# A change to a kernel

A Trainium2 kernel in raw Bass. Each change is traced through the code before it is run; then its result is given, and at the end why.

## The inputs

From the reference program:

~~~python
D_MODEL = 1024
BATCH = 1
SEQ = 256
DEPTH = 1
N_DIFF_HEADS = 8
DIFF_HEAD_DIM = 64
DIFF_V_DIM = 2 * DIFF_HEAD_DIM
DIFF_WIDTH = N_DIFF_HEADS * DIFF_V_DIM
POOL_WINDOWS = (2, 4, 8, 16)
N_POOL_GROUPS = len(POOL_WINDOWS)
POOL_GROUP_DIM = 128
POOL_WIDTH = N_POOL_GROUPS * POOL_GROUP_DIM
N_BRANCHES = 2
IN_COLS = 3 * DIFF_WIDTH + POOL_WIDTH + N_BRANCHES * D_MODEL
ROPE_THETA = 500000.0
ROT_DIM = DIFF_HEAD_DIM // 4
Q_BLOCK = 128
N_EXPERTS = 32
TOP_K = 4
D_FF_EXPERT = D_MODEL
SWIGLU_ALPHA = 1.702
SWIGLU_LIMIT = 7.0
NORM_EPS = 1e-6
SUBLN_EPS = 1e-5
N_MOD = 6
NEG_BIG = -1e30
kernel_name = "hybrid_diffattn_pool_moe_block"
_drawn_inputs = setup_inputs
def setup_inputs(seed: int = 0) -> dict:
    key = jax.random.key(seed)
    ks = jax.random.split(key, 26)
    L, D, E, F = DEPTH, D_MODEL, N_EXPERTS, D_FF_EXPERT
    def nrm(k, shape, s):
        return jax.random.normal(k, shape, jnp.float32) * s
    x = nrm(ks[0], (BATCH, SEQ, D), 1.0)
    c = nrm(ks[1], (BATCH, D), 1.0)
    positions = (jax.random.randint(ks[2], (BATCH, 1), 0, 1024) + jnp.arange(SEQ)[None, :]).astype(jnp.int32)
    return {
        "x": x,
        "c": c,
        "positions": positions,
        "w_ada": nrm(ks[3], (L, D, N_MOD * D), D ** -0.5),
        "b_ada": nrm(ks[4], (L, N_MOD * D), 0.01),
        "g_pre_mix": 1.0 + nrm(ks[5], (L, D), 0.05),
        "w_in": nrm(ks[6], (L, D, IN_COLS), D ** -0.5),
        "lambda_q1": nrm(ks[7], (L, DIFF_HEAD_DIM), 0.1),
        "lambda_k1": nrm(ks[8], (L, DIFF_HEAD_DIM), 0.1),
        "lambda_q2": nrm(ks[9], (L, DIFF_HEAD_DIM), 0.1),
        "lambda_k2": nrm(ks[10], (L, DIFF_HEAD_DIM), 0.1),
        "g_subln": 1.0 + nrm(ks[11], (L, DIFF_V_DIM), 0.05),
        "w_pool": nrm(ks[12], (L, N_POOL_GROUPS, POOL_GROUP_DIM, POOL_GROUP_DIM), POOL_GROUP_DIM ** -0.5),
        "pool_scale": 1.0 + nrm(ks[13], (L, POOL_WIDTH), 0.1),
        "w_proj_a": nrm(ks[14], (L, DIFF_WIDTH, D), DIFF_WIDTH ** -0.5),
        "w_proj_b": nrm(ks[15], (L, POOL_WIDTH, D), POOL_WIDTH ** -0.5),
        "w_out": nrm(ks[16], (L, D, D), D ** -0.5),
        "g_post_mix": 1.0 + nrm(ks[17], (L, D), 0.05),
        "g_pre_ffn": 1.0 + nrm(ks[18], (L, D), 0.05),
        "w_router": nrm(ks[19], (L, D, E), D ** -0.5),
        "b_router": nrm(ks[20], (L, E), 0.01),
        "w_exp1": nrm(ks[21], (L, E, D, 2 * F), D ** -0.5),
        "b_exp1": nrm(ks[22], (L, E, 2 * F), 0.01),
        "w_exp2": nrm(ks[23], (L, E, F, D), F ** -0.5),
        "b_exp2": nrm(ks[24], (L, E, D), 0.01),
        "g_post_ffn": 1.0 + nrm(ks[25], (L, D), 0.05),
    }
def setup_inputs(seed=0):
    import zlib
    import numpy as np
    out = dict(_drawn_inputs(seed))
    spreads = {}
    factors = {'lambda_k1': 64.832,
     'lambda_q2': 3.535,
     'lambda_k2': 12.501,
     'b_router': 3.191,
     'b_exp1': 8.0,
     'b_exp2': 8.0,
     'lambda_q1': 18.384}
    for name, (base, spread) in spreads.items():
        noise = np.random.default_rng([zlib.crc32(name.encode()), seed]).standard_normal(out[name].shape)
        drawn = base * np.exp(spread * noise) if base else spread * noise
        out[name] = __import__('jax').numpy.asarray(drawn.astype(out[name].dtype))
    for name, factor in factors.items():
        out[name] = (out[name] * factor).astype(out[name].dtype)
    return out
~~~

## The kernel

This version passes the check below. Parts that the changes do not touch are left out, as marked.

~~~python
from contextlib import ExitStack
import numpy as np
import concourse.bass as bass
from concourse import mybir
F32 = mybir.dt.float32
I32 = mybir.dt.int32
F32R = mybir.dt.float32r
BF16 = mybir.dt.bfloat16
ALU = mybir.AluOpType
ACT = mybir.ActivationFunctionType
AX = mybir.AxisListType
P = 128
D = 1024
T = 256
NT = T // P
KD = D // P
# ... lines 17 to 25 left out
E = 32
# ... lines 27 to 33 left out
LAM_INIT = 0.2
SCALE = DH ** -0.5
BIG = 1e30
IN_COLS = 3 * D + POOL_W + 2 * D
# ... lines 38 to 43 stand in the diff
RAW_SLOTS = 3
SLOT = KD * COLS
C_IDENT = 0
C_MASK = C_IDENT + P
# ... lines 48 to 60 left out
def pool_bands():
    s, q = np.arange(T)[:, None], np.arange(T)[None, :]
# ... lines 63 to 65 left out
        for tt in range(NT):
# ... lines 67 to 77 left out
W1_CHUNKS = 4
W2_CHUNKS = 2
CH = W1_CHUNKS + W2_CHUNKS
KH = KD // 2
HALF_CHUNK = KH * COLS
HI_RING, LO_RING = 4, 3
HALVES = 2 * CH
PARTS = 3
# ... lines 86 to 100 left out
def turn_parts():
    rest, parts = 2 * np.pi, []
    for bits in (10, 10, 24):
        scale = 2.0 ** (bits - 1 - np.floor(np.log2(rest)))
# ... lines 105 to 108 left out
def block_kernel(nc, A, out):
    w_ada, w_in = A["w_ada"][0], A["w_in"][0]
    w1, w2 = A["w_exp1"][0], A["w_exp2"][0]
    with ExitStack() as ctx:
        def sb(name, shape, dt=F32):
            return ctx.enter_context(nc.sbuf_tensor(name, shape, dt))
        def sem(name):
            return ctx.enter_context(nc.semaphore(name))
        ring = sb("ring", [P, NSLOT, SLOT])
        x = sb("x", [P, NT, D])
        consts = sb("consts", [P, C_COLS])
        gt = sb("gt", [P, 2, D])
        ones = sb("ones", [P, P])
        st = sb("st", [P, 16])
        root = sb("root", [P, 3, NT * H])
        b1p = sb("b1p", [PARTS * E, 2 * FF], BF16)
        pick = sb("pick", [PARTS * E, E, P], BF16)
        pick1 = sb("pick1", [PARTS * E, E])
        ident_b = sb("ident_b", [P, P], BF16)
# ... lines 128 to 136 stand in the diff
        def pre(name, shape, dt=F32):
            return before.enter_context(nc.sbuf_tensor(name, shape, dt))
        with ExitStack() as before:
            hT = pre("hT", [P, KD, T])
            qk = pre("qk", [P, NT, 2 * D])
            qkT = pre("qkT", [P, 2 * H, T])
            v = pre("v", [P, NT, D])
            u = pre("u", [P, NT, POOL_W])
            gates = pre("gates", [P, NT, 2 * D])
# ... lines 146 to 152 left out
            pos_i = pre("pos_i", [P, NT], I32)
# ... lines 154 to 156 left out
            junk = pre("junk", [P, D])
# ... lines 158 to 161 left out
            sm = pre("sm", [P, 2, 2, T])
            out_ss = pre("out_ss", [P, 2 * NT])
            nbias = pre("nbias", [P, 2, 2])
            rsum = pre("rsum", [P, 2, 2])
            rinv = pre("rinv", [P, 2, 2])
            attT = pre("attT", [P, 2, NT, P])
# ... lines 168 to 185 stand in the diff
        xe_lo = sb("xe_lo", [P, KD, SLOTS], F32R)
        act_t = sb("act_t", [P, FF])
        aT_hi = sb("aT_hi", [P, FB, SLOTS], F32R)
        aT_lo = sb("aT_lo", [P, FB, SLOTS], F32R)
# ... lines 190 to 197 stand in the diff
        def bank(b):
            return ps[b - 4][:, :] if b >= 4 else ps_s[b // 2][:, b % 2, :]
        qk_flat = qk[:, :, :].rearrange("p a b -> p (a b)")
        xn = qk_flat[:, 0:NT * D].rearrange("p (a b) -> p a b", a=NT)
        o = xn
        mixed = xn
        mg = qk_flat[:, NT * D:2 * NT * D].rearrange("p (a b) -> p a b", a=NT)
# ... lines 205 to 207 left out
        squares = qkT_flat[:, 0:2 * NT * COLS].rearrange("p (a b) -> p a b", a=2 * NT)
        oT = qkT[:, 0:KD, :]
        g_flat = gates[:, :, :].rearrange("p a b -> p (a b)")
        dT = g_flat[:, 0:NG * T].rearrange("p (g t) -> p g t", g=NG)
        b1raw = v[:, :, :].rearrange("p a b -> p (a b)")[0:PARTS * E, :]
# ... lines 213 to 219 stand in the diff
        ident = consts[:, C_IDENT:C_IDENT + P]
        def raw_chunk(j):
            return ring[:, j % RAW_SLOTS, :]
        chunk_loaded = [sem(f"chunk{j}_loaded") for j in range(CH)]
# ... lines 224 to 246 left out
        b2_loaded = sem("b2_loaded")
# ... lines 248 to 279 left out
        h2_part1 = sem("h2_part1")
        h2_ready = sem("h2_ready")
        logits_done = sem("logits_done")
        mask_ready = sem("mask_ready")
        ex_ready = sem("ex_ready")
        comb_ready = sem("comb_ready")
        comb_turned = sem("comb_turned")
# ... lines 287 to 292 stand in the diff
        hi_ready = sem("hi_ready")
        lo_ready = sem("lo_ready")
        l1_used = sem("l1_used")
# ... lines 296 to 301 left out
        gathered = sem("gathered")
        xe_hi_ready = sem("xe_hi_ready")
        xe_lo_ready = sem("xe_lo_ready")
# ... lines 305 to 311 stand in the diff
        prel_ready = sem("prel_ready")
        y_ready = sem("y_ready")
        g_act_ready = sem("g_act_ready")
# ... lines 315 to 318 left out
        def _(sp):
            def source(kind, b):
                if kind == "ada":
                    return w_ada[:, b * COLS:(b + 1) * COLS].rearrange("(k p) n -> p k n", p=P)
                if kind == "in":
                    return w_in[:, b * COLS:(b + 1) * COLS].rearrange("(k p) n -> p k n", p=P)
                if kind == "pa":
                    return A["w_proj_a"][0][:, b * COLS:(b + 1) * COLS].rearrange("(k p) n -> p k n", p=P)
                if kind == "pb":
                    return A["w_proj_b"][0].rearrange("(k p) n -> p k n", p=P)
                return A["w_out"][0][:, b * COLS:(b + 1) * COLS].rearrange("(k p) n -> p k n", p=P)
            def wait_used(n):
                kind, b = CHUNKS[n]
                if kind == "ada" and b in ADA_COLS:
                    sp.wait_ge(mod_done, b + 1)
                elif kind == "in" and b < Z_EARLY:
                    sp.wait_ge(z_done, NT * (b + 1))
                elif (kind, b) in FILL_CHUNKS:
                    sp.wait_ge(fill_done, FILL_LAST[(kind, b)] + 1)
                elif kind == "pa":
                    sp.wait_ge(proj_a_done, NT * (b + 1))
                elif kind == "pb":
                    sp.wait_ge(proj_b_done, 2 * NT)
                else:
                    sp.wait_ge(out_done, NT + b + 1)
            def load_expert(e, j):
# ... lines 345 to 348 left out
                sp.dma_start(raw_chunk(j).rearrange("p (k n) -> p k n", n=COLS), src.rearrange("a (k p) n -> p (a k) n", p=P)).then_inc(chunk_loaded[j], 16)
# ... lines 350 to 357 left out
            ):
                sp.dma_start(dst, src).then_inc(rows_loaded, 16)
            def load(n):
# ... lines 361 to 365 left out
                sp.dma_start(dst, source(kind, b)).then_inc(slot_loaded[n % NSLOT], 16)
            load(0)
            for tt in range(NT):
                sp.dma_start(x[:, tt, :], A["x"][0, tt * P:(tt + 1) * P, :]).then_inc(x_loaded, 16)
# ... lines 370 to 373 left out
            for part in range(PARTS):
                sp.dma_start(b1raw[part * E:(part + 1) * E, :], A["b_exp1"][0]).then_inc(b1_loaded, 16)
            for dst, src in (
                (lams[:, 0, :], A["lambda_q1"].broadcast_to((P, DH))),
                (lams[:, 1, :], A["lambda_k1"].broadcast_to((P, DH))),
                (lams[:, 2, :], A["lambda_q2"].broadcast_to((P, DH))),
                (lams[:, 3, :], A["lambda_k2"].broadcast_to((P, DH))),
            ):
                sp.dma_start(dst, src).then_inc(head_loaded, 16)
            for dst, src in (
                (gt[:, 0, :], A["b_ada"][:, 2 * D:3 * D].broadcast_to((P, D))),
                (gt[:, 1, :], A["b_ada"][:, 5 * D:6 * D].broadcast_to((P, D))),
                (br[:, :], A["b_router"].broadcast_to((P, E))),
# ... lines 387 to 389 left out
            ):
                sp.dma_start(dst, src).then_inc(vec_loaded, 16)
            for n in range(6, NPRE):
                load(n)
            for j in range(CH):
                if j < RAW_SLOTS:
                    wait_used(NPRE - NSLOT + j)
                else:
# ... lines 398 to 404 stand in the diff
                    sp.wait_ge(lo_ready, n * HALVES + 2 * (CH + j - RAW_SLOTS + 1))
                    load_expert(e, j)
            for tt in range(NT):
                sp.wait_ge(y_ready, tt + 1)
                sp.dma_start(out[0, tt * P:(tt + 1) * P, :], y_sb[:, tt, :]).then_inc(stored, 16)
            sp.wait_ge(stored, 16 * NT)
        @block.tensor
        def _(pe):
# ... lines 413 to 416 left out
            def turn(src, done, group, b):
                for kk in range(2):
                    for tt in range(NT):
                        at = kk * T + tt * P
                        last = nc.tensor.transpose(bank(b)[:, at:at + P],
                                                   src[:, tt, (2 * group + kk) * P:(2 * group + kk + 1) * P], ident)
                last.then_inc(done, 1)
            def product(dst, lhs, rhs, k_tiles):
                for k in range(k_tiles):
                    last = nc.tensor.matmul(dst, lhs(k), rhs(k), start=(k == 0), stop=(k == k_tiles - 1))
                return last
# ... lines 428 to 430 left out
            nc.tensor.transpose(bank(0)[:, 0:R_ALL], rows[:, :], ident[0:R_ALL, 0:R_ALL]).then_inc(rows_turned, 1)
# ... lines 432 to 529 left out
            for i in range(2 * NT):
                half, tt = i // NT, i % NT
                product(bank(4 + i), lambda g: yT[:, g, tt * P:(tt + 1) * P],
                        lambda g: chunk(n, NG)[:, g, half * COLS:(half + 1) * COLS], NG).then_inc(proj_b_done, 1)
# ... lines 534 to 537 left out
            for i in range(2 * NT):
# ... lines 539 to 541 left out
                product(bank(i), lambda k: hT[:, k, tt * P:(tt + 1) * P], lambda k: chunk(m)[:, k, :],
# ... lines 543 to 546 left out
            for j in range(4):
                pe.wait_ge(h2T_ready, 2 * (j + 1))
                for tt in range(NT):
                    for kk in range(2):
                        k = 2 * j + kk
                        last = nc.tensor.transpose(bank(j)[:, (tt * 2 + kk) * P:(tt * 2 + kk + 1) * P],
                                                   hT[:, k, tt * P:(tt + 1) * P], ident)
                last.then_inc(h2_back, 1)
            for tt in range(NT):
                last = product(bank(4)[:, tt * E:(tt + 1) * E], lambda k: hT[:, k, tt * P:(tt + 1) * P],
                               lambda k: wr[:, k, :], KD)
            last.then_inc(logits_done, 1)
            pe.wait_ge(mask_ready, 1)
# ... lines 560 to 579 stand in the diff
                    k = half * KH + kk
                    for part in range(PARTS):
                        for tt in range(NT):
                            last = nc.tensor.matmul(bank(6 + half)[:, kk * SLOTS:(kk + 1) * SLOTS],
                                                    hp[:, part, tt, k * P:(k + 1) * P], onehot[:, tt, :],
                                                    start=(part == 0 and tt == 0), stop=(part == PARTS - 1 and tt == NT - 1))
                last.then_inc(gathered, 1)
            def chunk_product(j, n, hi, lo, e):
                dst = bank(4 + j % 2)[:, :]
                if j < W1_CHUNKS:
                    nc.tensor.matmul(dst, pick[:, bass.ds(e, 1), :].rearrange("p a t -> p (a t)"),
                                     b1p[:, j * COLS:(j + 1) * COLS], start=True, stop=False)
                for half in range(2):
                    unit = 2 * j + half
                    pe.wait_ge(lo_ready, n * HALVES + (unit + 1))
                    if half and j == W1_CHUNKS:
                        pe.wait_ge(aT_hi_ready, n * 2 + 2)
                        pe.wait_ge(aT_lo_ready, n * 2 + 2)
                    for kk in range(KH):
                        k = half * KH + kk
                        w_h = w_hi[:, unit % HI_RING, kk * COLS:(kk + 1) * COLS]
                        w_l = w_lo[:, unit % LO_RING, kk * COLS:(kk + 1) * COLS]
                        nc.tensor.matmul(dst, hi[:, k, :], w_h, start=(k == 0 and j >= W1_CHUNKS), stop=False)
                        nc.tensor.matmul(dst, hi[:, k, :], w_l, start=False, stop=False)
                        last = nc.tensor.matmul(dst, lo[:, k, :], w_h, start=False, stop=(k == KD - 1))
                    last.then_inc(half_done, 1)
            def turn_activations(j, n):
                pe.wait_ge(a_ready, n * W1_CHUNKS + (j + 1))
                for f in range(2 * j, 2 * j + 2):
                    last = nc.tensor.transpose(bank(6 + j // 2)[:, (f % 4) * SLOTS:(f % 4 + 1) * SLOTS],
                                               act_t[:, f * P:(f + 1) * P], ident)
                if j % 2:
                    last.then_inc(a_turned, 1)
# ... lines 613 to 643 stand in the diff
                        for part in range(PARTS):
                            for tt in range(NT):
                                last = nc.tensor.matmul(bank(7)[:, T:T + 1], onehot[:, tt, :], cp[:, tt, part, bass.ds(e, 1)],
                                                        start=(part == 0 and tt == 0),
                                                        stop=(part == PARTS - 1 and tt == NT - 1))
                        last.then_inc(sel_turned, 1)
                    if j >= 1:
                        if j == 3:
                            pe.wait_ge(sel_ready, n + 2)
                        turn_activations(j - 1, n)
                if ahead:
                    pe.wait_ge(aT_hi_ready, n * 2 + 1)
                    pe.wait_ge(aT_lo_ready, n * 2 + 1)
                    gather(n + 2, 0)
                turn_activations(3, n)
                for j in range(W1_CHUNKS, CH):
                    pe.wait_ge(l1_used, n * W1_CHUNKS + (j - 1))
                    if j == W1_CHUNKS:
                        pe.wait_ge(aT_hi_ready, n * 2 + 1)
                        pe.wait_ge(aT_lo_ready, n * 2 + 1)
                    chunk_product(j, n, aT_hi, aT_lo, e)
                    if ahead and j == W1_CHUNKS:
                        gather(n + 2, 1)
# ... lines 667 to 673 stand in the diff
        def _(act):
            def copy(dst, src):
                return nc.scalar.activation(dst, src, ACT.Copy)
# ... lines 677 to 680 left out
            for i in range(Z_EARLY * NT):
# ... lines 682 to 687 left out
                dst = (qk[:, tt, b * COLS:(b + 1) * COLS] if b < 4 else
                       v[:, tt, (b - 4) * COLS:(b - 3) * COLS] if b < 6 else u[:, tt, :])
                copy(dst, bank(i % 4)[:, :]).then_inc(z_copied, 1)
            for j in range(8):
                act.wait_ge(qk_turned, j + 1)
                copy(qkT[:, 2 * j:2 * j + 2, :], bank(4 + j % 4)[:, :]).then_inc(qkT_ready, 1)
            for r, gain in enumerate(("g_post_mix", "g_post_ffn")):
                act.dma_start(gpost[:, r, :], A[gain].broadcast_to((P, D))).then_inc(gpost_loaded, 16)
            for j in range(2):
                act.wait_ge(pool_done, j + 1)
                copy(dT[:, 2 * j:2 * j + 2, :], bank(j)[:, :]).then_inc(pool_copied, 1)
# ... lines 699 to 708 left out
            for i in range(UNITS + 2):
                if i < UNITS:
                    exponents(i)
                if i < FILL_ACT:
                    b, tt = FILLS[i][0][1] - Z_EARLY, FILLS[i][1]
                    act.wait_ge(fill_done, i + 1)
                    copy(gates[:, tt, b * COLS:(b + 1) * COLS], bank(6 + i % 2)[:, :]).then_inc(fill_act, 1)
                if 1 <= i <= UNITS:
# ... lines 717 to 721 left out
                    copy(attT[:, j % 2, 0:n, :], bank(4)[:, 0:n * P]).then_inc(attT_ready, 1)
                if i >= 2:
# ... lines 724 to 728 left out
                    copy(o[:, tt, h * DV:(h + 1) * DV], bank(5)[:, 0:DV]).then_inc(o_copied, 1)
            for tt in range(NT):
                nc.scalar.activation(gates[:, tt, :], gates[:, tt, :], ACT.Sigmoid).then_inc(gates_ready, 1)
            for j in range(4):
                act.wait_ge(o_turned, j + 1)
                nc.scalar.activation(oT[:, 2 * j:2 * j + 2, :], bank(4 + j)[:, :], ACT.Copy,
                                     scale=gsub[:, 0:1]).then_inc(oT_ready, 1)
            for j in range(4):
                act.wait_ge(m_turned, j + 1)
                copy(hT[:, 2 * j:2 * j + 2, :], bank(4 + j)[:, :]).then_inc(mT_ready, 1)
# ... lines 739 to 742 left out
            for j in range(4):
                act.wait_ge(h2_back, j + 1)
                copy(hp[:, 0, :, 2 * j * P:(2 * j + 2) * P], bank(j)[:, :].rearrange("p (t c) -> p t c", t=NT)
                     ).then_inc(h2_part1, 1)
            act.wait_ge(mg_ready, 2 * NT)
            act.dma_start(b2, A["b_exp2"][0]).then_inc(b2_loaded, 16)
            act.wait_ge(mask_ready, 1)
            for tt in range(NT):
# ... lines 751 to 759 stand in the diff
                    if j < CH:
                        act.wait_ge(chunk_loaded[j], n * 16 + 16)
# ... lines 762 to 778 stand in the diff
                    nc.scalar.activation(sg[:, :], zg[:, :], ACT.Sigmoid, scale=ALPHA).then_inc(sig_ready, 1)
                def weights(unit):
                    if ahead or unit < HALVES:
                        rounded_weights(unit, n)
                for j in range(CH):
                    if j == 3:
                        sigmoid(j)
                    weights(2 * j + 5)
                    if j < 3:
                        sigmoid(j)
                    if j == 1:
                        act.wait_ge(sel_turned, n + 1)
                        copy(wslot[:, :], bank(7)[:, T:T + 1])
                        copy(selT[:, :], bank(7)[:, 0:T]).then_inc(sel_ready, 1)
                        act.wait_ge(sel_ready, n + 2)
                    if j == 2:
                        act.wait_ge(a_turned, n * 2 + 1)
                        copy(aT_hi[:, 0:FB // 2, :], bank(6)[:, :]).then_inc(aT_hi_ready, 1)
                    if j == 3:
                        if ahead:
                            rounded_tokens(n * 2 + 3, 0)
                        act.wait_ge(a_turned, n * 2 + 2)
# ... lines 801 to 809 stand in the diff
            with act.Fori(0, last_item) as n:
                item(n, True)
            item(last_item, False)
            act.wait_ge(y_done, 1)
            for tt in range(NT):
                nc.scalar.activation(y_junk, ps_s[tt][:, :, :].rearrange("p a b -> p (a b)"), ACT.Square,
                                     accum_out=st[:, 6 + tt:7 + tt]).then_inc(y_squared, 1)
                act.wait_ge(y_squared, tt + 1)
        @block.vector
        def _(dve):
            steps = [0]
            def step(ins):
                steps[0] += 1
                ins.then_inc(dve_step, 1)
                dve.wait_ge(dve_step, steps[0])
# ... lines 825 to 851 left out
            for tt in range(NT):
                nc.vector.tensor_scalar(xn[:, tt, :], x[:, tt, :], st[:, tt:tt + 1], None, ALU.mult).then_inc(xn_ready, 1)
# ... lines 854 to 892 left out
            for tt in range(NT):
# ... lines 894 to 902 left out
                nc.vector.tensor_tensor(t2, rope_tmp[:, 2], rope_tmp[:, 3], ALU.add).then_inc(roped, 1)
# ... lines 904 to 918 left out
            def mask_scores(i):
# ... lines 920 to 925 left out
                nc.vector.tensor_tensor(sm[:, b, :, 0:n], ps_s[b][:, :, 0:n], causal, ALU.add).then_inc(scores_copied, 1)
# ... lines 927 to 929 left out
            def combine(i):
# ... lines 931 to 936 left out
                nc.vector.scalar_tensor_tensor(sm[:, b, 0, 0:n], sm[:, b, 0, 0:n], rinv[:, b, 0:1],
                                               sm[:, b, 1, 0:n], ALU.mult, ALU.add).then_inc(att_ready, 1)
# ... lines 939 to 976 left out
            for i in range(2 * NT):
# ... lines 978 to 981 left out
                part = mg[:, tt, half * COLS:(half + 1) * COLS]
                nc.vector.tensor_tensor(part, part, junk[:, 0:COLS], ALU.add).then_inc(mg_ready, 1)
# ... lines 984 to 998 left out
            step(nc.vector.memset(logit[:, :, E:E + 8], SENTINEL))
            step(nc.vector.memset(ones[:, :], 1.0))
            dve.wait_ge(logits_done, 1)
            step(nc.vector.tensor_tensor(logit[:, :, 0:E], bank(4)[:, 0:NT * E].rearrange("p (t e) -> p t e", t=NT),
                                         br[:, :].unsqueeze(1).broadcast_to((P, NT, E)), ALU.add))
            for tt in range(NT):
                step(nc.vector.max(top8[:, tt, :], logit[:, tt, :]))
            step(nc.vector.memset(top8[:, :, TOPK:8], SENTINEL))
            for tt in range(NT):
                step(nc.vector.match_replace(repl[:, tt, :], top8[:, tt, :], logit[:, tt, :], TAKEN))
            step(nc.vector.tensor_scalar(negtop[:, :], top8[:, :, 0], -1.0, None, ALU.mult))
            nc.vector.tensor_tensor(mask[:, :, :], repl[:, :, 0:E], logit[:, :, 0:E], ALU.not_equal
                                    ).then_inc(mask_ready, 1)
            dve.wait_ge(mask_ready, 1)
            dve.wait_ge(ex_ready, NT)
            step(nc.vector.tensor_tensor(ex[:, :, :], ex[:, :, :], mask[:, :, :], ALU.mult))
            step(nc.vector.tensor_reduce(wsum[:, :], ex[:, :, :], AX.X, ALU.add))
# ... lines 1016 to 1074 stand in the diff
                for tt in range(NT):
# ... lines 1076 to 1084 stand in the diff
                                        w_hi[:, unit % HI_RING, :].bitcast(F32), ALU.subtract).then_inc(lo_ready, 1)
            def rest_tokens(count, half):
                dve.wait_ge(xe_hi_ready, count)
# ... lines 1088 to 1094 stand in the diff
                rest_weights(unit, 0)
            def item(n, ahead):
                def link(ins):
# ... lines 1098 to 1104 stand in the diff
                    nc.vector.tensor_scalar(zg[:, :], z[:, 0:COLS:2], LIMIT, None, ALU.min).then_inc(gate_ready, 1)
                    nc.vector.tensor_scalar(zu[:, :], z[:, 1:COLS:2], LIMIT, -LIMIT, ALU.min, ALU.max
                                            ).then_inc(l1_used, 1)
                def activate(j):
                    dve.wait_ge(sig_ready, n * W1_CHUNKS + (j + 1))
                    dve.wait_ge(gate_ready, n * W1_CHUNKS + (j + 1))
                    dve.wait_ge(l1_used, n * W1_CHUNKS + (j + 1))
                    nc.vector.tensor_tensor(zg[:, :], zg[:, :], sg[:, :], ALU.mult).then_inc(g_act_ready, 1)
                    dve.wait_ge(g_act_ready, n * W1_CHUNKS + (j + 1))
                    nc.vector.scalar_tensor_tensor(act_t[:, j * 2 * P:(j + 1) * 2 * P], zu[:, :], 1.0, zg[:, :],
                                                   ALU.add, ALU.mult).then_inc(a_ready, 1)
                def rest_activations(half):
                    dve.wait_ge(aT_hi_ready, n * 2 + (half + 1))
# ... lines 1118 to 1123 stand in the diff
                for j in range(CH):
                    if j < 3:
                        clamp(j)
                        weights(2 * j + 4)
                        activate(j)
                        if j == 2:
                            rest_activations(0)
                            if ahead:
                                e = dve.value_load(item_e_i[0:1, bass.ds(n + 1, 1)], min_val=0, max_val=E - 1)
                                one_hot(e, n + 1, link)
                        weights(2 * j + 5)
                    elif j == 3:
                        clamp(j)
                        activate(j)
                        if ahead:
                            rest_tokens(n * 2 + 3, 0)
# ... lines 1140 to 1149 stand in the diff
            item(last_item, False)
            dve.wait_ge(y_squared, NT)
            inverse_rms(st[:, 6:6 + NT], D, EPS)
            for tt in range(NT):
                y = ps_s[tt][:, :, :].rearrange("p a b -> p (a b)")
                step(nc.vector.scalar_tensor_tensor(y_sb[:, tt, :], y, st[:, 6 + tt:7 + tt], gt[:, 1, :],
                                                    ALU.mult, ALU.mult))
                nc.vector.tensor_tensor(y_sb[:, tt, :], y_sb[:, tt, :], x[:, tt, :], ALU.add).then_inc(y_ready, 1)
        @block.gpsimd
        def _(pool):
            steps = [0]
            def step(ins):
                steps[0] += 1
                ins.then_inc(pool_step, 1)
                pool.wait_ge(pool_step, steps[0])
            pool.wait_ge(b1_loaded, 16 * PARTS)
            step(nc.gpsimd.tensor_copy(b1p[:, :], b1raw))
            for part in range(1, PARTS):
                own = slice(part * E, (part + 1) * E)
# ... lines 1169 to 1196 left out
~~~

## The check

Each version is built for the chip and then run in the instruction-level simulator with its race detector on. The run must end, and the outputs must be finite and agree with the reference within bounds. A version can fail by a data race, a semaphore race, a deadlock, NaN or inf, wrong values, a read of memory that it has not written, or a refusal by the build. The simulator fills memory that was never written with NaN and refuses most reads of bytes that still belong to an earlier tile. The race detector takes semaphore waits and drains, with what follows from them, as order. Queue order serves between TensorE's matmuls and transposes, except in the row-tile case below; on another engine it does not order a compute instruction's write after an earlier compute instruction's read, whatever the distance. It also counts as data races, when nothing orders them, two engines on one PSUM bank and 32-partition quadrant, reads included; two matmuls from different row tiles of one tiling mode into one bank and quadrant; and two Pool instructions in which different Q7 cores both read or both write the same 16 partitions, the cores being counted from each operand's start partition. A wait on an engine's compute instruction covers its earlier compute instructions. Most reads of SBUF or PSUM bytes last written under another tensor's name are refused, padding included.

## Change 1, to the kernel above

~~~diff
--- before.py
+++ after.py
@@ -38,6 +38,7 @@
 PI = float(np.float32(np.pi))
 SLOTS = 128
 MAX_ROUNDS = T // SLOTS
+assert MAX_ROUNDS == 2
 ITEMS = E + TOPK * T // SLOTS + 1
 COLS = 512
 NSLOT = 4
@@ -128,9 +129,17 @@
         hp = sb("hp", [P, PARTS, NT, D], BF16)
         cp = sb("cp", [P, NT, PARTS, E], BF16)
         posm = sb("posm", [P, NT, E])
+        logit = sb("logit", [P, NT, E + 8])
+        mask = sb("mask", [P, NT, E])
+        ex = sb("ex", [P, NT, E])
+        comb = sb("comb", [P, NT, E])
+        combT = sb("combT", [E, T])
+        rounds = sb("rounds", [E, 1])
+        cum = sb("cum", [E, 1])
+        before_n = sb("before_n", [E, 2 * ITEMS + 1])
         item_base = sb("item_base", [P, ITEMS])
         item_e_i = sb("item_e_i", [P, ITEMS], I32)
-        last_i = sb("last_i", [P, E], I32)
+        last_i = sb("last_i", [P, 1], I32)
         pool_mark = sb("pool_mark", [P, 1])
         prel = sb("prel", [P, NT])
         onehot = sb("onehot", [P, NT, SLOTS], BF16)
@@ -168,18 +177,10 @@
             ss_h = pre("ss_h", [P, NT, H])
             wr = pre("wr", [P, KD, E])
             br = pre("br", [P, E])
-            logit = pre("logit", [P, NT, E + 8])
             top8 = pre("top8", [P, NT, 8])
             repl = pre("repl", [P, NT, E + 8])
-            mask = pre("mask", [P, NT, E])
-            ex = pre("ex", [P, NT, E])
             negtop = pre("negtop", [P, NT])
             wsum = pre("wsum", [P, NT])
-            comb = pre("comb", [P, NT, E])
-            combT = pre("combT", [E, T])
-            cum = pre("cum", [P, 2, E])
-            rounds = pre("rounds", [P, E])
-            item_e = pre("item_e", [P, ITEMS])
         w_hi = sb("w_hi", [P, HI_RING, HALF_CHUNK], F32R)
         w_lo = sb("w_lo", [P, LO_RING, HALF_CHUNK], F32R)
         xe_hi = sb("xe_hi", [P, KD, SLOTS], F32R)
@@ -190,8 +191,9 @@
         zg = sb("zg", [P, COLS // 2])
         zu = sb("zu", [P, COLS // 2])
         sg = sb("sg", [P, COLS // 2])
-        ye = sb("ye", [P, D])
-        selT = sb("selT", [P, T])
+        ye_hi = sb("ye_hi", [P, D], F32R)
+        ye_lo = sb("ye_lo", [P, D], F32R)
+        selT = sb("selT", [P, T], F32R)
         wslot = sb("wslot", [P, 1])
         ps = [ctx.enter_context(nc.psum_tensor(f"ps{b}", [P, COLS], F32)) for b in range(4)]
         ps_s = [ctx.enter_context(nc.psum_tensor(f"pss{b}", [P, 2, COLS], F32)) for b in range(2)]
@@ -213,7 +215,6 @@
         wpool = g_flat[:, 1536:2048].rearrange("p (g d) -> p g d", g=NG)
         bands = g_flat[:, 2048:4096].rearrange("p (a g t) -> p a g t", a=NT, g=NG)
         yT = u[:, :, :].rearrange("p a b -> p (a b)").rearrange("p (g t) -> p g t", g=NG)
-        le = hT[:, :, :].rearrange("p a b -> p (a b)")[:, 0:ITEMS * E].rearrange("p (n e) -> p n e", e=E)
         b2 = g_flat[0:E, 3072:4096]
         y_sb = ring[:, 0, 0:NT * D].rearrange("p (a b) -> p a b", a=NT)
         y_junk = ring[:, 1, 0:D]
@@ -287,6 +288,10 @@
         combT_ready = sem("combT_ready")
         places_done = sem("places_done")
         items_ready = sem("items_ready")
+        rounds_ready = sem("rounds_ready")
+        rounds_summed = sem("rounds_summed")
+        before_ready = sem("before_ready")
+        before_done = sem("before_done")
         tables_ready = sem("tables_ready")
         pool_step = sem("pool_step")
         half_done = sem("half_done")
@@ -305,7 +310,8 @@
         onehot_ready = sem("onehot_ready")
         sel_turned = sem("sel_turned")
         sel_ready = sem("sel_ready")
-        ye_ready = sem("ye_ready")
+        ye_hi_ready = sem("ye_hi_ready")
+        ye_lo_ready = sem("ye_lo_ready")
         y_done = sem("y_done")
         y_squared = sem("y_squared")
         dve_step = sem("dve_step")
@@ -398,7 +404,7 @@
                     sp.wait_ge(lo_ready, 2 * (j - RAW_SLOTS + 1))
                 load_expert(0, j)
             sp.wait_ge(items_ready, 1)
-            last_item = sp.value_load(last_i[0:1, E - 1:E], min_val=E - 1, max_val=ITEMS - 2)
+            last_item = sp.value_load(last_i[0:1, 0:1], min_val=E - 1, max_val=ITEMS - 2)
             with sp.Fori(0, last_item) as n:
                 e = sp.value_load(item_e_i[0:1, bass.ds(n + 1, 1)], min_val=0, max_val=E - 1)
                 for j in range(CH):
@@ -560,20 +566,14 @@
             tri = consts[:, C_TRI:C_TRI + P]
             product(bank(5)[:, 0:E], lambda s: tri, lambda s: mask[:, 0, :], 1)
             product(bank(5)[:, E:2 * E], lambda s: (ones[:, :], tri)[s], lambda s: mask[:, s, :], 2)
-            product(bank(5)[:, 2 * E:3 * E], lambda s: ones[:, :], lambda s: mask[:, s, :], 2).then_inc(places_done, 1)
-            pe.wait_ge(comb_ready, 1)
-            for tt in range(NT):
-                last = nc.tensor.transpose(bank(6)[0:E, tt * P:(tt + 1) * P], comb[:, tt, :], ident)
-            last.then_inc(comb_turned, 1)
-            pe.wait_ge(combT_ready, 1)
-            pe.wait_ge(b2_loaded, 16)
-            pe.wait_ge(h2_ready, 4)
-            for i in range(2 * NT):
-                tt, half = i // 2, i % 2
-                last = nc.tensor.matmul(bank(i)[:, :], combT[:, tt * P:(tt + 1) * P],
-                                        b2[:, half * COLS:(half + 1) * COLS], start=True, stop=False,
-                                        skip_group_check=True)
-            last.then_inc(half_done, LO_RING)
+            product(bank(5)[0:E, 2 * E:2 * E + 1], lambda s: mask[:, s, :], lambda s: ones[:, 0:1], NT
+                    ).then_inc(places_done, 1)
+            pe.wait_ge(rounds_ready, 1)
+            nc.tensor.matmul(bank(4)[0:E, 4 * E:4 * E + 1], tri[0:E, 0:E], rounds[:, :], start=True, stop=True
+                             ).then_inc(rounds_summed, 1)
+            pe.wait_ge(before_ready, 1)
+            nc.tensor.matmul(bank(5)[:, 4 * E:4 * E + 2 * ITEMS + 1], ones[0:E, :], before_n[:, :], start=True, stop=True
+                             ).then_inc(before_done, 1)
             def gather(count, half):
                 pe.wait_ge(onehot_ready, count)
                 for kk in range(KH):
@@ -613,31 +613,41 @@
             def scatter(last_one):
                 for i in range(2 * NT):
                     tt, half = i // 2, i % 2
-                    last = nc.tensor.matmul(bank(i)[:, :], selT[:, tt * P:(tt + 1) * P],
-                                            ye[:, half * COLS:(half + 1) * COLS], start=False, stop=last_one,
-                                            skip_group_check=True)
+                    for part in (ye_hi, ye_lo):
+                        last = nc.tensor.matmul(bank(i)[:, :], selT[:, tt * P:(tt + 1) * P],
+                                                part[:, half * COLS:(half + 1) * COLS], start=False,
+                                                stop=last_one and part is ye_lo, skip_group_check=True)
                 if last_one:
                     last.then_inc(y_done, 1)
+            pe.wait_ge(comb_ready, 1)
+            for tt in range(NT):
+                last = nc.tensor.transpose(bank(4)[0:E, tt * P:(tt + 1) * P], comb[:, tt, :], ident)
+            last.then_inc(comb_turned, 1)
+            for half in range(2):
+                gather(1, half)
+            pe.wait_ge(combT_ready, 1)
+            pe.wait_ge(b2_loaded, 16)
+            pe.wait_ge(h2_ready, 4)
+            for i in range(2 * NT):
+                tt, half = i // 2, i % 2
+                nc.tensor.matmul(bank(i)[:, :], combT[:, tt * P:(tt + 1) * P],
+                                 b2[:, half * COLS:(half + 1) * COLS], start=True, stop=False, skip_group_check=True)
             pe.wait_ge(items_ready, 1)
             pe.wait_ge(tables_ready, 1)
-            last_item = pe.value_load(last_i[0:1, E - 1:E], min_val=E - 1, max_val=ITEMS - 2)
-            for half in range(2):
-                gather(1, half)
+            last_item = pe.value_load(last_i[0:1, 0:1], min_val=E - 1, max_val=ITEMS - 2)
             def item(n, ahead):
                 e = pe.value_load(item_e_i[0:1, bass.ds(n, 1)], min_val=0, max_val=E - 1)
                 pe.wait_ge(xe_hi_ready, n * 2 + 2)
                 pe.wait_ge(xe_lo_ready, n * 2 + 2)
                 for j in range(W1_CHUNKS):
                     if j < 2:
-                        pe.wait_ge(ye_ready, n * 2 + (j + 1))
+                        pe.wait_ge(ye_lo_ready, n * 2 + (j + 1))
                     else:
                         pe.wait_ge(l1_used, n * W1_CHUNKS + (j - 1))
                     chunk_product(j, n, xe_hi, xe_lo, e)
-                    if j == 0:
-                        pe.wait_ge(ye_ready, n * 2 + 2)
+                    if j == 1:
                         pe.wait_ge(sel_ready, n + 1)
                         scatter(False)
-                    if j == 1:
                         for tt in range(NT):
                             nc.tensor.matmul(bank(7)[:, tt * P:(tt + 1) * P], onehot[:, tt, :], ident_b[:, :],
                                              start=True, stop=True)
@@ -667,7 +677,7 @@
             with pe.Fori(0, last_item) as n:
                 item(n, True)
             item(last_item, False)
-            pe.wait_ge(ye_ready, last_item * 2 + 4)
+            pe.wait_ge(ye_lo_ready, last_item * 2 + 4)
             pe.wait_ge(sel_ready, last_item + 2)
             scatter(True)
         @block.scalar
@@ -751,9 +761,7 @@
                 nc.scalar.activation(ex[:, tt, :], logit[:, tt, 0:E], ACT.Exp,
                                      bias=negtop[:, tt:tt + 1]).then_inc(ex_ready, 1)
             act.wait_ge(comb_turned, 1)
-            copy(combT[:, :], bank(6)[0:E, 0:T]).then_inc(combT_ready, 1)
-            act.wait_ge(items_ready, 1)
-            last_item = act.value_load(last_i[0:1, E - 1:E], min_val=E - 1, max_val=ITEMS - 2)
+            copy(combT[:, :], bank(4)[0:E, 0:T]).then_inc(combT_ready, 1)
             def rounded_weights(unit, n):
                 j, half = unit // 2, unit % 2
                 if half == 0:
@@ -762,17 +770,21 @@
                     else:
                         act.wait_ge(chunk_loaded[j - CH], n * 16 + 32)
                 if unit >= HI_RING:
-                    act.wait_ge(half_done, n * HALVES + (unit - HI_RING + 1 + LO_RING))
+                    act.wait_ge(half_done, n * HALVES + (unit - HI_RING + 1))
                 nc.scalar.activation(w_hi[:, unit % HI_RING, :],
                                      raw_chunk(j)[:, half * HALF_CHUNK:(half + 1) * HALF_CHUNK],
                                      ACT.Copy).then_inc(hi_ready, 1)
             def rounded_tokens(count, half):
                 act.wait_ge(gathered, count)
                 copy(xe_hi[:, half * KH:(half + 1) * KH, :], bank(6 + half)[:, :]).then_inc(xe_hi_ready, 1)
+            for unit in range(3):
+                rounded_weights(unit, 0)
             for half in range(2):
                 rounded_tokens(half + 1, half)
-            for unit in range(5):
+            for unit in range(3, 5):
                 rounded_weights(unit, 0)
+            act.wait_ge(items_ready, 1)
+            last_item = act.value_load(last_i[0:1, 0:1], min_val=E - 1, max_val=ITEMS - 2)
             def item(n, ahead):
                 def sigmoid(j):
                     act.wait_ge(gate_ready, n * W1_CHUNKS + (j + 1))
@@ -801,9 +813,9 @@
                         copy(aT_hi[:, FB // 2:FB, :], bank(7)[:, :]).then_inc(aT_hi_ready, 1)
                     if j >= W1_CHUNKS:
                         half = j - W1_CHUNKS
-                        act.wait_ge(half_done, n * HALVES + (2 * j + 2 + LO_RING))
-                        nc.scalar.activation(ye[:, half * COLS:(half + 1) * COLS], bank(4 + half)[:, :], ACT.Copy,
-                                             scale=wslot[:, 0:1]).then_inc(ye_ready, 1)
+                        act.wait_ge(half_done, n * HALVES + (2 * j + 2))
+                        nc.scalar.activation(ye_hi[:, half * COLS:(half + 1) * COLS], bank(4 + half)[:, :], ACT.Copy,
+                                             scale=wslot[:, 0:1]).then_inc(ye_hi_ready, 1)
                     if ahead and j == W1_CHUNKS:
                         rounded_tokens(n * 2 + 4, 1)
                     weights(2 * j + 6)
@@ -1016,59 +1028,22 @@
             step(nc.vector.reciprocal(wsum[:, :], wsum[:, :]))
             nc.vector.tensor_tensor(comb[:, :, :], ex[:, :, :], wsum[:, :].unsqueeze(2).broadcast_to((P, NT, E)), ALU.mult
                                     ).then_inc(comb_ready, 1)
-            def parts_of(rest, parts):
-                for i, part in enumerate(parts):
-                    step(nc.vector.tensor_copy(part, rest))
-                    if i < len(parts) - 1:
-                        step(nc.vector.tensor_tensor(rest, rest, part, ALU.subtract))
-            dve.wait_ge(comb_ready, 1)
-            step(nc.vector.tensor_copy(ex[:, :, :], comb[:, :, :]))
-            parts_of(ex[:, :, :], [cp[:, :, i, :] for i in range(PARTS)])
-            for j in range(4):
-                dve.wait_ge(h2_part1, j + 1)
-                cols = slice(2 * j * P, (2 * j + 2) * P)
-                rest = junk[:, 0:COLS].rearrange("p (t c) -> p t c", t=NT)
-                last = nc.vector.tensor_tensor(rest, bank(j)[:, :].rearrange("p (t c) -> p t c", t=NT),
-                                               hp[:, 0, :, cols], ALU.subtract)
-                last.then_inc(h2_ready, 1)
-                dve.wait_ge(h2_ready, j + 1)
-                parts_of(rest, [hp[:, i, :, cols] for i in range(1, PARTS)])
+            count = bank(5)[0:E, 2 * E:2 * E + 1]
             dve.wait_ge(places_done, 1)
+            nc.vector.tensor_scalar(rounds[:, :], count, float(SLOTS), 1.0, ALU.is_gt, ALU.add).then_inc(rounds_ready, 1)
             step(nc.vector.scalar_tensor_tensor(posm[:, :, :], bank(5)[:, 0:NT * E], 1.0,
                                                 mask[:, :, :].rearrange("p t e -> p (t e)"), ALU.add, ALU.mult))
             step(nc.vector.tensor_scalar(posm[:, :, :], posm[:, :, :], -1.0, None, ALU.add))
-            count = bank(5)[:, 2 * E:3 * E]
-            step(nc.vector.memset(rounds[:, :], 1.0))
-            for r in range(1, MAX_ROUNDS):
-                step(nc.vector.tensor_scalar(cum[:, 0, :], count, float(r * SLOTS), None, ALU.is_gt))
-                step(nc.vector.tensor_tensor(rounds[:, :], rounds[:, :], cum[:, 0, :], ALU.add))
-            step(nc.vector.tensor_copy(cum[:, 0, :], rounds[:, :]))
-            a, s = 0, 1
-            while s < E:
-                nc.vector.tensor_copy(cum[:, 1 - a, 0:s], cum[:, a, 0:s])
-                step(nc.vector.tensor_tensor(cum[:, 1 - a, s:E], cum[:, a, s:E], cum[:, a, 0:E - s], ALU.add))
-                a, s = 1 - a, 2 * s
-            step(nc.vector.tensor_scalar(last_i[:, :], cum[:, a, :], -1.0, None, ALU.add))
             items = consts[:, C_IOTA:C_IOTA + ITEMS]
-            step(nc.vector.tensor_tensor(le[:, :, :], cum[:, a, :].unsqueeze(1).broadcast_to((P, ITEMS, E)),
-                                         items.unsqueeze(2).broadcast_to((P, ITEMS, E)), ALU.is_le))
-            step(nc.vector.tensor_reduce(item_e[:, :], le[:, :, :], AX.X, ALU.add))
-            step(nc.vector.tensor_scalar(item_e[:, :], item_e[:, :], float(E - 1), None, ALU.min))
-            step(nc.vector.tensor_tensor(le[:, :, :], le[:, :, :], rounds[:, :].unsqueeze(1).broadcast_to((P, ITEMS, E)),
-                                         ALU.mult))
-            step(nc.vector.tensor_reduce(item_base[:, :], le[:, :, :], AX.X, ALU.add))
-            step(nc.vector.tensor_tensor(item_base[:, :], items, item_base[:, :], ALU.subtract))
-            step(nc.vector.tensor_scalar(item_base[:, :], item_base[:, :], float(SLOTS), None, ALU.mult))
-            step(nc.vector.tensor_copy(item_e_i[:, :], item_e[:, :]))
-            dve.wait_ge(half_done, LO_RING)
-            step(nc.vector.memset(ye[:, :], 0.0))
-            step(nc.vector.memset(selT[:, :], 0.0))
-            nc.vector.memset(prel[:, :], 0.0).then_inc(ye_ready, 2)
-            nc.vector.memset(zg[:, :], 0.0).then_inc(sel_ready, 1)
-            dve.wait_ge(ye_ready, 2)
-            dve.wait_ge(sel_ready, 1)
-            nc.vector.memset(st[:, 14:16], 0.0).then_inc(items_ready, 1)
-            last_item = dve.value_load(last_i[0:1, E - 1:E], min_val=E - 1, max_val=ITEMS - 2)
+            dve.wait_ge(rounds_ready, 1)
+            dve.wait_ge(rounds_summed, 1)
+            step(nc.vector.tensor_tensor(cum[:, :], bank(4)[0:E, 4 * E:4 * E + 1], rounds[:, :], ALU.add))
+            nc.vector.tensor_scalar(before_n[:, 0:ITEMS], items[0:E, :], cum[:, 0:1], None, ALU.is_ge)
+            nc.vector.tensor_scalar(before_n[:, ITEMS:2 * ITEMS], items[0:E, :], cum[:, 0:1], rounds[:, 0:1],
+                                    ALU.is_ge, ALU.mult)
+            nc.vector.tensor_copy(before_n[:, 2 * ITEMS:], rounds[:, :]).then_inc(before_ready, 1)
+            dve.wait_ge(before_ready, 1)
+            step(nc.vector.memset(item_base[:, 0:1], 0.0))
             def one_hot(e, n, then):
                 then(nc.vector.tensor_scalar(prel[:, :], posm[:, :, bass.ds(e, 1)],
                                              item_base[:, bass.ds(n, 1)], None, ALU.subtract))
@@ -1076,9 +1051,40 @@
                     last = nc.vector.tensor_scalar(onehot[:, tt, :], consts[:, C_IOTA:C_IOTA + SLOTS],
                                                    prel[:, tt:tt + 1], None, ALU.is_equal)
                 last.then_inc(onehot_ready, 1)
+            def item_tables():
+                dve.wait_ge(before_done, 1)
+                table = bank(5)[:, 4 * E:4 * E + 2 * ITEMS + 1]
+                step(nc.vector.tensor_scalar(item_e_i[:, :], table[:, 0:ITEMS], float(E - 1), None, ALU.min))
+                step(nc.vector.tensor_scalar(last_i[:, :], table[:, 2 * ITEMS:], -1.0, None, ALU.add))
+                step(nc.vector.tensor_tensor(item_base[:, :], items, table[:, ITEMS:2 * ITEMS], ALU.subtract))
+                nc.vector.tensor_scalar(item_base[:, :], item_base[:, :], float(SLOTS), None, ALU.mult
+                                        ).then_inc(items_ready, 1)
+                dve.wait_ge(items_ready, 1)
+            h2_bank = lambda j: bank(j)[:, :].rearrange("p (t c) -> p t c", t=NT)
+            for j in range(4):
+                dve.wait_ge(h2_part1, j + 1)
+                cols = slice(2 * j * P, (2 * j + 2) * P)
+                rest = junk[:, (j % 2) * COLS:(j % 2 + 1) * COLS].rearrange("p (t c) -> p t c", t=NT)
+                nc.vector.tensor_tensor(rest, h2_bank(j), hp[:, 0, :, cols], ALU.subtract).then_inc(h2_ready, 1)
+                dve.wait_ge(h2_ready, j + 1)
+                step(nc.vector.tensor_copy(hp[:, 1, :, cols], rest))
+                step(nc.vector.tensor_tensor(hp[:, 2, :, cols], rest, hp[:, 1, :, cols], ALU.subtract))
+            one_hot(0, 0, step)
+            item_tables()
+            step(nc.vector.tensor_copy(cp[:, :, 0, :], comb[:, :, :]))
+            step(nc.vector.tensor_tensor(ex[:, :, :], comb[:, :, :], cp[:, :, 0, :], ALU.subtract))
+            step(nc.vector.tensor_copy(cp[:, :, 1, :], ex[:, :, :]))
+            step(nc.vector.tensor_tensor(cp[:, :, 2, :], ex[:, :, :], cp[:, :, 1, :], ALU.subtract))
+            nc.vector.memset(ye_hi[:, :].bitcast(F32), 0.0)
+            nc.vector.memset(ye_lo[:, :].bitcast(F32), 0.0).then_inc(ye_lo_ready, 2)
+            nc.vector.memset(selT[:, :].bitcast(F32), 0.0).then_inc(sel_ready, 1)
+            dve.wait_ge(ye_lo_ready, 2)
+            dve.wait_ge(sel_ready, 1)
+            last_item = dve.value_load(last_i[0:1, 0:1], min_val=E - 1, max_val=ITEMS - 2)
             def rest_weights(unit, n):
                 j, half = unit // 2, unit % 2
-                dve.wait_ge(half_done, n * HALVES + (unit + 1))
+                if unit >= LO_RING:
+                    dve.wait_ge(half_done, n * HALVES + (unit - LO_RING + 1))
                 dve.wait_ge(hi_ready, n * HALVES + (unit + 1))
                 nc.vector.tensor_tensor(w_lo[:, unit % LO_RING, :],
                                         raw_chunk(j)[:, half * HALF_CHUNK:(half + 1) * HALF_CHUNK],
@@ -1088,7 +1094,6 @@
                 nc.vector.tensor_tensor(xe_lo[:, half * KH:(half + 1) * KH, :], bank(6 + half)[:, :],
                                         xe_hi[:, half * KH:(half + 1) * KH, :].bitcast(F32), ALU.subtract
                                         ).then_inc(xe_lo_ready, 1)
-            one_hot(0, 0, step)
             for half in range(2):
                 rest_tokens(half + 1, half)
             for unit in range(4):
@@ -1098,7 +1103,7 @@
                     ins.then_inc(prel_ready, 1)
                     dve.wait_ge(prel_ready, n + 1)
                 def clamp(j):
-                    dve.wait_ge(half_done, n * HALVES + (2 * j + 2 + LO_RING))
+                    dve.wait_ge(half_done, n * HALVES + (2 * j + 2))
                     if j:
                         dve.wait_ge(a_ready, n * W1_CHUNKS + j)
                     z = bank(4 + j % 2)[:, :]
@@ -1118,6 +1123,12 @@
                     blocks = slice(half * FB // 2, (half + 1) * FB // 2)
                     nc.vector.tensor_tensor(aT_lo[:, blocks, :], bank(6 + half)[:, :], aT_hi[:, blocks, :].bitcast(F32),
                                             ALU.subtract).then_inc(aT_lo_ready, 1)
+                def rest_results(half):
+                    dve.wait_ge(ye_hi_ready, n * 2 + (half + 1))
+                    own = slice(half * COLS, (half + 1) * COLS)
+                    nc.vector.scalar_tensor_tensor(ye_lo[:, own], bank(4 + half)[:, :], wslot[:, 0:1],
+                                                   ye_hi[:, own].bitcast(F32), ALU.mult, ALU.subtract
+                                                   ).then_inc(ye_lo_ready, 1)
                 def weights(unit):
                     if ahead or unit < HALVES:
                         rest_weights(unit, n)
@@ -1140,10 +1151,15 @@
                         rest_activations(1)
                         weights(2 * j + 4)
                         weights(2 * j + 5)
+                    elif j == W1_CHUNKS:
+                        weights(2 * j + 4)
+                        if ahead:
+                            rest_tokens(n * 2 + 4, 1)
+                        weights(2 * j + 5)
                     else:
+                        rest_results(0)
                         weights(2 * j + 4)
-                        if ahead and j == W1_CHUNKS:
-                            rest_tokens(n * 2 + 4, 1)
+                        rest_results(1)
                         weights(2 * j + 5)
             with dve.Fori(0, last_item) as n:
                 item(n, True)
~~~

### Trace

1. Hunks in order.
- An assert that `MAX_ROUNDS` is 2.
- `logit`, `mask`, `ex`, `comb`, `combT`, `rounds` and `cum` leave the `before` stack for permanent space; `before_n` is new; `last_i` becomes [P, 1]; `item_e` and `le` go.
- `ye` becomes `ye_hi`/`ye_lo`, F32R; `selT` becomes F32R.
- Four semaphores are new for the table; `ye_ready` splits into two.
- PE: counts as a column in bank 5, two K=32 matmuls (bank 4 column 128, bank 5 columns 128..210), comb transposes moved to bank 4, `gather(1, …)` hoisted, scatter doubled and moved to j == 1.
- ACT: weight units 0..2 before the first tokens; `LO_RING` offset dropped from `half_done`.
- DVE: new table code, h2 parts, initial memsets, `rest_results`, new ring wait.

2. Table values. `product(bank(5)[0:E, 2 * E:2 * E + 1], mask, ones[:, 0:1])` gives each expert's count on its own partition. `rounds` = (count > 128) + 1, right for T = 256. `posm` in the passing code uses (x + 1)·mask − 1 against an iota from 0, so `tri` is strict; hence `tri[0:E,0:E]` over `rounds` is the exclusive sum, and `cum` adds `rounds` back. `before_n` holds [items ≥ cum], that times rounds, and rounds: 41 + 41 + 1 = 83 columns. The ones-matmul sums over 32 partitions, so every partition gets expert, base and total. `last_i` = total − 1, at most 39 = `ITEMS - 2`. The values agree with the removed code.

3. Does bank 4 column 128 get overwritten before DVE reads it? The comb transposes write columns 0..255 of bank 4. PE first passes `pe.wait_ge(before_ready, 1)`, which DVE raises after the `cum` step has read column 128. Logits were read before `mask_ready`. The `before_n` matmul into bank 5 is also behind `before_ready`, after the `posm` and count reads. Closed, also as a bank collision.

4. Operands. `cum` adds PSUM to SBUF; `item_base` takes SBUF then PSUM; `rest_results` takes one PSUM tensor and one SBUF tensor, with `wslot` a pointer scalar. The PSUM page allows one PSUM tensor input. Two pointer scalars (`cum`, `rounds`) are both F32. All start at partition 0. Matmul outputs stay inside one bank: 211 of 512 columns. Legal.

5. Same-engine order on DVE. `dve.wait_ge(comb_ready, 1)` is gone, yet `cp` reads `comb` and `ex` is rewritten. The later `step(...)` on `posm` waits on a later DVE instruction, and that covers the `comb` instruction. `rounds` is read after `rounds_ready`, `cum` after its step. `item_base[:, 0:1]` is set to 0 by a step, read by `one_hot(0, 0, step)`, then rewritten in full after that step; the true base of item 0 is 0 and its expert is 0. `rest` alternates halves of `junk`, each reader stepped. No gap shows.

6. Overlaid bytes, the real danger. Before-stack offsets: hT 0–8K, qk 8–24K, qkT 24–40K, v 40–48K, u 48–52K, gates 52–68K. After: w_hi 0–32K, w_lo 32–56K, xe_hi 56–60K, xe_lo 60–64K, act_t 64–68K. ACT now writes w_hi units 0..2 early, over hT and qk. It has passed `comb_turned`, which PE raises after the logits read hT and which follows DVE's `comb_ready`, so `mg` is finished too. `le` in hT would have been hit, but it is removed. `b2` lies in gates at 64–68K, under act_t; xe_lo stops at 64K, and act_t is first written after chunk 0 completes, later than the b2 matmuls. `logit`, `ex`, `mask` and `comb` are permanent now. The later `wr`, `br`, `negtop` lie beyond 68K, reachable by `ye_lo`, `selT`; those memsets come after DVE's own steps, after `logits_done` and `ex_ready`. Pool's read of `b1raw` precedes attention's writes to `v`; its lines are left out.

7. Space. Permanent growth is about 2.4 KiB plus 4 KiB for the second `ye`; the total cannot be formed from printed lines. The printed after-part is about 88 KiB beside roughly 109 KiB plus `consts`, which leaves room.

8. Prelude deadlock? DVE: h2 parts need `h2_part1`, raised by ACT before its `mask_ready` wait. `one_hot` frees `gather(1, …)`; `before_done` comes earlier in PE order. `rest_tokens` needs ACT's `rounded_tokens`, behind units 0..2, which wait only for chunk loads. `rest_weights(3, 0)` needs `half_done` ≥ 1: PE's unit 0 wants items, tables, tokens, `ye_lo_ready` ≥ 1 and `lo_ready` ≥ 1, all earlier on DVE but for the tables, which are Pool's, and `xe_hi`, which is ACT's. ACT's unit 4 wants `half_done` ≥ 1 as well. SP's loads of chunks 3..5 want `lo_ready` 2, 4, 6, the last from unit 5 at j = 0. No cycle.

9. Loop trip n. DVE j = 4: unit 12 needs `half_done` 12n+10, then `rest_tokens(2n+4, 1)` after ACT's ye_hi half 0, then unit 13 needs 12n+11. j = 5: `rest_results(0)` needs `ye_hi_ready` 2n+1; unit 14 needs 12n+12; `rest_results(1)`; unit 15 needs 12n+13, PE's unit 0 of item n+1. That unit waits `ye_lo_ready` 2(n+1)+1 = 2 + 2n + 1, already given. PE j = 1 wants 2n+4, given by `rest_results(1)` before unit 15. ACT writes half 1 before `weights(16)`, which also wants 12n+13. Last item: units ≥ 12 are skipped; `last_item * 2 + 4` and `last_item + 2` are reached.

10. Reuse of `ye`, `wslot`, `selT`. ACT rewrites `wslot` and `selT` after `sel_turned`, which PE raises after the j == 1 scatter, itself after `ye_lo_ready` 2n+2, so after DVE's last `wslot` read. ye_hi is rewritten after `half_done` 12n+10, later than the scatter and DVE's reads. Bank 4 or 5 is read by ACT then DVE under `ye_hi_ready`, and PE rewrites it only after `ye_lo_ready`.

11. PE on PE: b2 matmuls are K=32 into banks 0..3, the scatter K=128 into the same, both from partition 0 and so one row tile, where queue order serves; the old wait through `half_done` is gone. Does anything else order them? PE's unit 3 waits `lo_ready` ≥ 4; DVE gives it only after `half_done` ≥ 1, raised by a matmul issued after the b2 ones. The scatter at j == 1 follows unit 3. Ordered.

12. Remaining doubt: the memsets write F32R tiles through `.bitcast(F32)`, while other producers of F32R write F32R. The Trainium skill does not say the build minds; zero is exact either way.

13. Nothing printed fails. The riskiest access is the K=128 scatter onto the b2 sums, but it is in the b2 matmuls' row tile, where queue order serves; the chain through `dve.wait_ge(half_done, n * HALVES + (unit - LO_RING + 1))` for unit 3 orders it too. The early w_hi writes over hT come next, closed by `act.wait_ge(comb_turned, 1)`. The forecast is a pass, with a small chance of a build refusal or a race in left-out lines.

Verdict before the run: it passes the check (chance of passing: 78 in 100).

### Result

The version passed the check.

## Why change 1 passed

A near version failed with a data race:

~~~text
PsumBankConflict: PSUM bank conflict (core 0): PE WRITE(ps1) and the earlier DVE READ(ps1) both use PSUM bank 1, partitions 0-31, and nothing orders them: the earlier instruction is DVE instruction #370 and engine PE is only synchronized with DVE instructions through #369.
Prior Instruction I-2885 : DVE TensorScalarPtr out=[dt.float32@posm_set:[[64, 128], [1, 64]]] in=[dt.float32@ps1_set:[[512, 128], [1, 64]], 1, dt.float32@mask_set:[[64, 128], [1, 64]]] op0=AluOpType.add reverse0=False op1=AluOpType.mult reverse1=False apply_transpose=False is_tensor_scalar_addr=False is_scalar_tensor_tensor=True is_tensor_tensor_scan=False negate_second_output=False  update:S[dve_step]++1
[cut]
~~~

From that version to this one:

~~~diff
--- before.py
+++ after.py
@@ -39,4 +39,5 @@
 SLOTS = 128
 MAX_ROUNDS = T // SLOTS
+assert MAX_ROUNDS == 2
 ITEMS = E + TOPK * T // SLOTS + 1
 COLS = 512
@@ -569,5 +570,5 @@
                     ).then_inc(places_done, 1)
             pe.wait_ge(rounds_ready, 1)
-            nc.tensor.matmul(bank(5)[0:E, 3 * E:3 * E + 1], tri[0:E, 0:E], rounds[:, :], start=True, stop=True
+            nc.tensor.matmul(bank(4)[0:E, 4 * E:4 * E + 1], tri[0:E, 0:E], rounds[:, :], start=True, stop=True
                              ).then_inc(rounds_summed, 1)
             pe.wait_ge(before_ready, 1)
@@ -1037,5 +1038,5 @@
             dve.wait_ge(rounds_ready, 1)
             dve.wait_ge(rounds_summed, 1)
-            step(nc.vector.tensor_tensor(cum[:, :], bank(5)[0:E, 3 * E:3 * E + 1], rounds[:, :], ALU.add))
+            step(nc.vector.tensor_tensor(cum[:, :], bank(4)[0:E, 4 * E:4 * E + 1], rounds[:, :], ALU.add))
             nc.vector.tensor_scalar(before_n[:, 0:ITEMS], items[0:E, :], cum[:, 0:1], None, ALU.is_ge)
             nc.vector.tensor_scalar(before_n[:, ITEMS:2 * ITEMS], items[0:E, :], cum[:, 0:1], rounds[:, 0:1],
~~~

The easiest place to break is the small matmul that sums `rounds`. PE issues it after `pe.wait_ge(rounds_ready, 1)`. DVE raises that on the `tensor_scalar` writing `rounds`, and its next instruction, the `posm` one, still reads `bank(5)[:, 0:NT * E]`.

The near version wrote the sum to `bank(5)[0:E, 3 * E:3 * E + 1]`. Its message fits: PE writes `ps1`, which is `bank(5)`, against DVE instruction #370, the `posm` read, while PE is synchronized only through #369, evidently the `rounds` instruction. The columns differ, but the bank and partitions 0-31 are shared. That rule comes from the check and the message; the Trainium skill's PSUM page likewise counts by bank and 32-partition quadrant, says such an overlap raises `PSUM_COLLISION`, and reports wrong data for colliding reads. The near version on a chip: not run.

Here the sum goes to `bank(4)[0:E, 4 * E:4 * E + 1]`. DVE's logits read of bank 4 precedes `mask_ready`, which PE has already waited for. The next PE write to bank 5, the `before_n` product, waits on `before_ready`, raised after the stepped `posm` read. The comb transposes into bank 4 come later in PE's order, so after the `cum` step has read its column.

The trace in hindsight. The forecast was right. Step 3 decided it: it placed the sum in bank 4 behind `mask_ready` and the `before_n` product behind `before_ready`, "after the posm and count reads". It did not spell out that bank 5 would have collided with the `posm` read, and step 13 ranked the scatter as riskier; the near version shows the bank choice mattered more. The recounted values hold: 41 items, 83 columns, `half_done` 12n+10 to 12n+13, `ye_lo_ready` 2n+4. The result settles for build and simulator the F32R memsets through `bitcast` (step 12) and the unformed space total (step 7). Steps 6 and 7 leaned partly on left-out lines, such as the Pool and attention order over `v`.

To carry over. When a change adds a small PE product released by one DVE increment, check which PSUM bank it writes against the DVE reads issued after that increment: by bank and 32-partition quadrant, not by column.
